# A change to a kernel

A Trainium2 kernel in raw Bass. Each change is traced through the code before it is run; then its result is given, and at the end why.

## The inputs

From the reference program:

~~~python
D_MODEL = 2048
BATCH = 1
SEQ = 256
DEPTH = 1
GRID_W = 64
CTX_LEN = 256
D_MIX = D_MODEL
GDN_HEADS = 8
GDN_DK = 128
GDN_DV = 128
GDN_W = GDN_HEADS * GDN_DV
FOURIER_W = D_MIX - GDN_W
FOURIER_GROUPS = 8
FOURIER_GC = FOURIER_W // FOURIER_GROUPS
CONV_K = 5
CHUNK = 64
D_FF = 5632
N_MOD = 9
RMS_EPS = 1e-6
L2_EPS = 1e-6
DT_MIN = 1e-3
DT_MAX = 1e-1
P_IN = 4 * GDN_W + 4 * GDN_HEADS + FOURIER_W
kernel_name = 'hybrid_gdn_fnet_macaron_prefix'
_drawn_inputs = setup_inputs
def setup_inputs(seed: int = 0) -> dict:
    key = jax.random.key(seed)
    ks = jax.random.split(key, 24)
    f32 = jnp.float32
    nrm = lambda kk, shape, fan: jax.random.normal(kk, shape, f32) * (fan ** -0.5)
    gain = lambda kk, shape: 1.0 + 0.02 * jax.random.normal(kk, shape, f32)
    dt = jnp.exp(jax.random.uniform(ks[14], (DEPTH, 2, GDN_HEADS), f32, math.log(DT_MIN), math.log(DT_MAX)))
    return {
        'x': jax.random.normal(ks[0], (BATCH, SEQ, D_MODEL), f32),
        'c': jax.random.normal(ks[1], (BATCH, D_MODEL), f32),
        'ctx': jax.random.normal(ks[2], (BATCH, CTX_LEN, D_MODEL), f32),
        'c_ctx': jax.random.normal(ks[3], (D_MODEL,), f32),
        'w_mod': 0.5 * nrm(ks[4], (DEPTH, D_MODEL, N_MOD * D_MODEL), D_MODEL),
        'b_mod': 0.02 * jax.random.normal(ks[5], (DEPTH, N_MOD * D_MODEL), f32),
        'g_pre': gain(ks[6], (DEPTH, 3, D_MODEL)),
        'g_post': gain(ks[7], (DEPTH, 3, D_MODEL)),
        'w1_gate': nrm(ks[8], (DEPTH, D_MODEL, D_FF), D_MODEL),
        'w1_up': nrm(ks[9], (DEPTH, D_MODEL, D_FF), D_MODEL),
        'w1_down': nrm(ks[10], (DEPTH, D_FF, D_MODEL), D_FF),
        'w_in': nrm(ks[11], (DEPTH, D_MODEL, P_IN), D_MODEL),
        'conv_w': nrm(ks[12], (DEPTH, CONV_K, 3 * GDN_W), CONV_K),
        'a_log': jnp.log(jax.random.uniform(ks[13], (DEPTH, 2, GDN_HEADS), f32, 1.0, 16.0)),
        'dt_bias': dt + jnp.log(-jnp.expm1(-dt)),
        'g_onorm': gain(ks[15], (DEPTH, GDN_DV)),
        'w_out': nrm(ks[16], (DEPTH, D_MIX, D_MODEL), D_MIX),
        'w2_gate': nrm(ks[17], (DEPTH, D_MODEL, D_FF), D_MODEL),
        'w2_up': nrm(ks[18], (DEPTH, D_MODEL, D_FF), D_MODEL),
        'w2_down': nrm(ks[19], (DEPTH, D_FF, D_MODEL), D_FF),
    }
def setup_inputs(seed=0):
    import zlib
    import numpy as np
    out = dict(_drawn_inputs(seed))
    spreads = {}
    factors = {'c_ctx': 3.379, 'g_pre': 5.954, 'g_post': 7.649, 'g_onorm': 8.0}
    for name, (base, spread) in spreads.items():
        noise = np.random.default_rng([zlib.crc32(name.encode()), seed]).standard_normal(out[name].shape)
        drawn = base * np.exp(spread * noise) if base else spread * noise
        out[name] = __import__('jax').numpy.asarray(drawn.astype(out[name].dtype))
    for name, factor in factors.items():
        out[name] = (out[name] * factor).astype(out[name].dtype)
    return out
~~~

## The kernel

This version passes the check below. Parts that the changes do not touch are left out, as marked.

~~~python
from contextlib import ExitStack
import numpy as np
import concourse.bass as bass
from concourse import mybir
F32 = mybir.dt.float32
F32R = mybir.dt.float32r
ALU = mybir.AluOpType
ACT = mybir.ActivationFunctionType
ds = bass.ds
P = 128
D = 2048
KT = D // P
CTX = 256
SEQ = 256
TOK = CTX + SEQ
DFF = 5632
HEADS = 8
GROUP = 512
ROUNDS = DFF // GROUP
GT = GROUP // P
# ... lines 21 to 31 left out
K_G, K_BETA, K_BG, K_GAMMA, K_KD, K_LASTF, K_LASTB, N_SC = 0, 1, 2, 3, 4, 5, 6, 7
# ... lines 33 to 35 left out
PAT_LAT = "wmm" * 8 + "w" * 4
PAT_B = "w" * 12
PAT_IN = "w" * 4
BOTH_ROWS = 3
LAT_ROWS = 4
# ... lines 41 to 44 left out
        self.iters, self.pattern = iters, pattern
        self.at = [n for n, c in enumerate(pattern) if c == "w"]
        self.mods = [n for n, c in enumerate(pattern) if c == "m"]
# ... lines 48 to 50 left out
S_A2 = Segment(S_A1, LAT_ROWS, PAT_LAT)
# ... lines 52 to 58 left out
S_F2L = Segment(S_F2, 1, PAT_B)
# ... lines 60 to 96 left out
def build_layer(nc, x, c, ctx, c_ctx, w_mod, b_mod, g_pre, g_post, w1_gate, w1_up, w1_down, w_in, conv_w,
                a_log, dt_bias, g_onorm, w_out, w2_gate, w2_up, w2_down, const1, const2, out):
    with ExitStack() as es:
        R_XN = 16512
        R_ACC = R_XN + 65536
        R_H = R_ACC + 32768
# ... lines 103 to 108 left out
        def sb(name, shape, offset, dt=F32):
            size = int(np.prod(shape[1:])) * 4
            assert offset % 32 == 0 and offset + size <= R_END, name
            return nc.alloc_sbuf_tensor_at(name, shape, dt, offset=offset)
# ... lines 113 to 122 left out
        xn = sb("xn", [P, 2, KT, TOK], R_XN, F32R)
        xn2 = sb("xn2", [P, 2, KT, SEQ], R_XN, F32R)
        x_in = sb("x_in", [P, 4, D], R_ACC)
        x_again = sb("x_again", [P, 4, D], R_XN)
        acc = sb("acc", [P, 4, D], R_ACC)
        y2 = sb("y2", [P, 2, D], R_ACC)
        h_parts = sb("h_parts", [P, 2, GT, TOK], R_H, F32R)
        h2_parts = sb("h2_parts", [P, 2, GT, SEQ], R_H, F32R)
        xt = sb("xt", [P, KT, TOK], R_XN + 4 * KT * TOK)
# ... lines 132 to 137 stand in the diff
        st_y, st_x = small("st_y", [P, 4, 4]), small("st_x", [P, 4, 2])
        sum_y, sum_x, ln_y, ln_x, r_y, r_x = (small(n, [P, 4]) for n in ("sum_y", "sum_x", "ln_y", "ln_x", "r_y", "r_x"))
        kv = sb("kv", [P, 2 * HEADS, TOK], R_ACC)
        qzf = sb("qzf", [P, 3 * HEADS, SEQ], R_TMP)
        silu_g = sb("silu_g", [P, 2, TOK], R_TMP)
        h_f32 = sb("h_f32", [P, 2, TOK], R_TMP + 4096)
        tmp = Bump(R_TMP, R_QZ)
        wk = tmp("wk", [P, 4, TOK])
# ... lines 146 to 157 left out
        post_g = cb("post_g", [P, 2, KT])
# ... lines 159 to 173 left out
        ident, ones = c1[:, 0:P], c1[:, P:2 * P]
# ... lines 175 to 211 left out
        xn_f = sb("xn_f", [P, KT, TOK], R_XN)
# ... lines 213 to 217 left out
        dft_t = c2[:, C_DFT + 2 * P:].rearrange("p (f t n) -> p f t n", f=2, t=2)
        HALVES = (slice(0, CHUNK), slice(CHUNK, P))
# ... lines 220 to 226 stand in the diff
            return a[:, n, :] if r == 0 else a[:, 2 * n:2 * n + 2, :]
        def slot_of(n, r):
# ... lines 229 to 233 left out
        def down_bank(tiles, jj, t):
# ... lines 235 to 239 left out
        WIDE_BANKS = (2, 6)
# ... lines 241 to 244 left out
        def both(m):
# ... lines 246 to 261 left out
        ps = es.enter_context(nc.psum_tensor("ps", [P, 8, 512], F32))
        def sem(name):
            return es.enter_context(nc.semaphore(name))
        vec_in, c1_in, x_re, c2_in, out_sem = sem("vec_in"), sem("c1_in"), sem("x_re"), sem("c2_in"), sem("out_sem")
        x_landed = [sem(f"x_landed{n}") for n in range(4)]
        raw_landed = [sem(f"raw_landed{n}") for n in range(RAW_SLOTS)]
        raw_free = [sem(f"raw_free{n}") for n in range(RAW_SLOTS)]
        hi_ready = sem("hi_ready")
        even_ready = sem("even_ready")
        units_done = sem("units_done")
        vecs_T, vecs_ok, c_ok, mod_T, mod_ok, mod_copied = (
            sem("vecs_T"), sem("vecs_ok"), sem("c_ok"), sem("mod_T"), sem("mod_ok"), sem("mod_copied"))
        cpad_zero = sem("cpad_zero")
        ssq_ok, ms_ok, root_ok, rb_ok, x_scaled, xT_ok, xT_used = (
# ... lines 276 to 282 stand in the diff
        in_copied = sem("in_copied")
        g_sum, u_sum = sem("g_sum"), sem("u_sum")
        def chunk_src(w, rows, r0, n_rows, col, n_cols):
            return w[0].rearrange("(k p) n -> p k n", p=P)[:, ds(r0, n_rows), ds(col, n_cols)]
        mod_half, scaled_ctx = sem("mod_half"), sem("scaled_ctx")
        xt_ok, pick_ok, mac_ctx, mod_mm = sem("xt_ok"), sem("pick_ok"), sem("mac_ctx"), sem("mod_mm")
        PER = {
# ... lines 290 to 299 left out
        hs = {k: sem(k) for k in PER}
        center_ok, conv_op, tile_ok, proj_copied, masks_in, const_ok, pz_ok = (
            sem("center_ok"), sem("conv_op"), sem("tile_ok"), sem("proj_copied"), sem("masks_in"), sem("const_ok"),
            sem("pz_ok"))
        early_in = sem("early_in")
        nsq_ok, nss_mm, nln_ok, nr_ok, norm_ok = sem("nsq_ok"), sem("nss_mm"), sem("nln_ok"), sem("nr_ok"), sem("norm_ok")
        out_ok = sem("out_ok")
        ab_sem = {k: sem(k) for k in ("ab_x", "ab_abs", "ab_e", "ab_ln", "ab_w", "ab_r0", "ab_rw", "ab_r", "ab_sp", "ab_m",
                                      "ab_me", "ab_g", "ab_b", "ab_ea", "abT", "abT_ok", "gcum", "gexp", "ab_bg")}
        class Head:
            def __init__(self, eng, h):
                self.eng, self.h = eng, h
            def wait(self, name, n=None):
                self.eng.wait_ge(hs[name], self.h * PER[name] + (PER[name] if n is None else n))
            def last(self, *names):
                self.ago(1, *names)
            def ago(self, back_by, *names):
                if self.h >= back_by:
                    for name in names:
                        self.eng.wait_ge(hs[name], (self.h - back_by + 1) * PER[name])
# ... lines 320 to 323 left out
        def _(sp):
            def load(seg, i, n, src):
# ... lines 326 to 330 left out
                dst = raw[:, slot, :].rearrange("p (k n) -> p k n", k=k)
# ... lines 332 to 386 left out
            sp.wait_ge(hs["vt_mm"], HEADS * PER["vt_mm"])
            sp.wait_ge(hs["s_ok"], HEADS * PER["s_ok"])
            sp.wait_ge(hs["p_ok"], HEADS * PER["p_ok"])
# ... lines 390 to 395 left out
            for n in range(4):
                t, c0 = n // 2, 1024 * (n % 2)
                sp.wait_ge(out_ok, n + 1)
                sp.dma_start(out[0, t * P:(t + 1) * P, c0:c0 + 1024], acc3[:, t, c0:c0 + 1024]).then_inc(out_sem, 16)
            sp.wait_ge(out_sem, 64)
        @block.gpsimd
        def _(pool):
            for n in range(RAW_SLOTS):
                pool.sem_inc(raw_free[n], 1)
            pool.sem_inc(units_done, PART_SLOTS)
            pool.sem_inc(h_ok, 1)
# ... lines 407 to 413 stand in the diff
            pool.wait_ge(mod_ok, 16)
            pool.dma_start(masks4[:].rearrange("p n c -> p (n c)"), const2[:, 0:N_FULL * P]).then_inc(masks_in, 16)
# ... lines 416 to 418 left out
            def strict_beta(a):
                a.last("n_ok")
                nc.gpsimd.tensor_tensor(strict_b[:], every(P_STRICT),
                                        sc_all[:, K_BETA, a.h, :].unsqueeze(2).to_broadcast([P, STEPS, CHUNK]),
                                        ALU.mult).then_inc(hs["sb_ok"], 1)
            pool.wait_ge(units_done, PART_SLOTS + 2 * S_OUT.weight)
            pool.wait_ge(early_in, 16)
# ... lines 426 to 433 stand in the diff
                nc.scalar.preload_act_table_set("natural_log_exp_and_others")
# ... lines 435 to 449 left out
        def mixer_act(act, split_first):
# ... lines 451 to 454 left out
            def transposed(a):
                a.wait("nT_mm")
                a.ago(2, "y_mm", "s_half")
                nc.scalar.activation(flat(n_T[:, a.h % 2]), ps[:, B_B, :], ACT.Copy).then_inc(hs["nT_ok"], 1)
# ... lines 459 to 474 left out
            def fnet_mid(m):
                m.wait("f_a")
                m.last("f_b")
                nc.scalar.activation(flat(f_mid[:]), ps[:, B_A, :], ACT.Copy).then_inc(hs["f_mid_ok"], 1)
# ... lines 479 to 504 left out
            def out_hi(b):
                b.wait("o_n2")
                nc.scalar.activation(flat(xn2[:, 0, b.h:b.h + 1, :]), o_out[:], ACT.Copy).then_inc(hs["o_hi"], 1)
            act.wait_ge(norm_ok, 2 * HEADS)
# ... lines 509 to 538 left out
        def _(act):
            def split_hi(seg, i, j, b):
# ... lines 541 to 545 left out
                if b == 0:
                    act.wait_ge(raw_landed[slot], 16 * (lap + 1) + 16 * (len(seg.pattern) // RAW_SLOTS) * i)
# ... lines 548 to 557 stand in the diff
                nc.scalar.activation(sq_junk[:, n % 4, :], src, ACT.Square, accum_out=column).then_inc(sq_ok, 1)
            def last_squares(r, N, G, a, j):
                tiles = N // P
                for t in range(tiles):
                    act.wait_ge(down_added, added(G, N) + (tiles * j + t if tiles == 4 else j) + 2)
                    square(SQ_Y[r] + tiles * j + t, a[:, t, 512 * j:512 * j + 512], st_y[:, t, j:j + 1])
            def ffn_round(seg, i, G, N, gpart, row=None, last=False, j0=0, sums=None, early=False):
                ubase = PART_SLOTS + 2 * (seg.weight + j0) + 2 * len(seg.at) * i
                for u in range(24):
                    if u in (8, 16):
                        s = u // 8 - 1
# ... lines 569 to 574 stand in the diff
                        s = u // 12
                        act.wait_ge(h_ok, 2 * G + s + 1)
                        if N == SEQ:
                            act.wait_ge(g_sum, 2 * (G - ROUNDS) + s + 1)
                            gate_in = silu_g[:, :, 0:N]
                        else:
                            act.wait_ge(units_done, ubase + u)
                            gate_in = ps[:, 4 * s:4 * s + 2, 0:N]
                        nc.scalar.activation(silu_g[:, :, 0:N], gate_in, ACT.Silu).then_inc(silu_ok, 1)
                        if sums is not None and s == 1:
                            nc.scalar.preload_act_table_set("natural_log_exp_and_others")
                    if row is not None and u == 20:
# ... lines 587 to 600 stand in the diff
            def first_copy(q, r):
                p = S_ST.pos + S_ST.mods[8 * q + 4 * r + 3]
# ... lines 603 to 605 left out
                nc.scalar.activation(mod_row_st[:, r, :], ps[:, 6 + r, :], ACT.Copy).then_inc(mod_copied, 1)
            def first_round():
# ... lines 608 to 611 left out
                for u in range(16):
                    if u in (4, 8):
                        s = u // 4 - 1
                        act.wait_ge(h_ok, s + 2)
                        nc.scalar.activation(h_parts[:, 0, 2 * s:2 * s + 2, :], h_f32[:], ACT.Copy).then_inc(h_hi, 1)
# ... lines 617 to 625 left out
            act.dma_start(vec_rows[:, V_BMOD:V_BMOD + N_MOD, :],
                          b_mod[0].rearrange("(v k p) -> k v p", p=P, k=KT)).then_inc(vec_in, 16)
# ... lines 628 to 707 left out
            def conv_silu(n):
                act.wait_ge(conv_op, conv_total(n))
                s0 = 2 * (n % 2)
                if n < KV_PAIRS:
                    dst, src = kv[:, 2 * n:2 * n + 2, :], cv[:, s0:s0 + 2, :]
                else:
                    t = 2 * (n - KV_PAIRS)
                    dst, src = qzf[:, t:t + 2, :], cv[:, s0:s0 + 2, 0:SEQ]
                nc.scalar.activation(dst, src, ACT.Silu).then_inc(tile_ok, 1)
            def evict(n, N):
                bank = pair_bank(n)
# ... lines 719 to 746 left out
            for n, (seg, i, pr) in enumerate(PROJ):
                N = TOK if n < KV_PAIRS else SEQ
                if n == KV_PAIRS:
                    act.wait_ge(xn_ok, 2 * KT)
# ... lines 751 to 770 left out
            def split_first():
                act.wait_ge(hs["p_ok"], HEADS * PER["p_ok"])
                act.wait_ge(hs["qg_ok"], HEADS)
                act.wait_ge(hs["vt_mm"], HEADS * PER["vt_mm"])
                for b in range(2):
                    unit = 2 * S_OUT.weight + b
                    act.wait_ge(raw_landed[S_OUT.pos % RAW_SLOTS], 16 * (S_OUT.pos // RAW_SLOTS + 1))
                    nc.scalar.activation(parts[:, unit % PART_SLOTS, 0, :],
                                         raw[:, S_OUT.pos % RAW_SLOTS, b * UNIT:(b + 1) * UNIT],
                                         ACT.Copy).then_inc(hi_ready, 1)
            mixer_act(act, split_first)
# ... lines 782 to 789 stand in the diff
            norms(1, 2, xn2, lambda b: split_hi(S_F2, 0, 1, b))
            ffn_round(S_F2, 0, ROUNDS, SEQ, h2_parts, early=True)
            with act.Fori(1, S_F2.iters) as i:
                ffn_round(S_F2, i, i + ROUNDS, SEQ, h2_parts)
            ffn_round(S_F2L, 0, 2 * ROUNDS - 1, SEQ, h2_parts, last=True, sums=(2, acc3))
            inv_root(6, 2, sum_y, ln_y, r_y)
        def gates_dve(dve, part):
# ... lines 797 to 808 left out
            if part == 3:
                dve.wait_ge(A["ab_r0"], 1)
                dve.wait_ge(A["ab_rw"], 1)
                nc.vector.tensor_tensor(ab_e, ab_e, ab_w, ALU.mult).then_inc(A["ab_r"], 1)
# ... lines 813 to 817 left out
            if part == 4:
                dve.wait_ge(A["ab_sp"], 1)
                dve.wait_ge(A["ab_ea"], 1)
                nc.vector.tensor_scalar(ab_x, ab_x, ealog[:, 0:1], -1.0, ALU.mult, ALU.mult).then_inc(A["ab_g"], 1)
                dve.wait_ge(A["ab_me"], 1)
                nc.vector.tensor_tensor(ab_e, ab_ln, ab_w, ALU.mult).then_inc(A["ab_b"], 1)
            if part == 5:
                dve.wait_ge(A["abT"], 1)
                for n in range(2):
                    tr = ps[:, 7, 256 * n:256 * n + 256].rearrange("p (s a h) -> p a h s", a=4, h=HEADS)
                    for half in range(2):
                        rows = slice(64 * half, 64 * half + 64)
# ... lines 830 to 837 left out
        def mixer_dve(dve, split_first):
# ... lines 839 to 915 left out
            def fnet_lo(m):
                m.wait("f_hi")
                row = flat(xn2[:, 0, m.h + HEADS:m.h + HEADS + 1, :]).bitcast(F32)
# ... lines 919 to 1044 left out
        def _(dve):
# ... lines 1046 to 1079 left out
            def first_round():
                ubase = PART_SLOTS + 2 * S_R0.weight
                for u in range(16):
                    if u in (4, 8):
# ... lines 1084 to 1086 left out
                        nc.vector.tensor_tensor(h_f32[:], silu_g[:], ps[:, 4 + 2 * s:6 + 2 * s, :], ALU.mult)\
                            .then_inc(h_ok, 1)
                        dve.wait_ge(h_hi, s + 1)
                        nc.vector.tensor_tensor(h_parts[:, 1, 2 * s:2 * s + 2, :], h_f32[:],
                                                h_parts[:, 0, 2 * s:2 * s + 2, :].bitcast(F32), ALU.subtract)\
                            .then_inc(h_split, 1)
                    split_lo(S_R0, 0, u // 2 + 1, u % 2)
                    if u >= 8 and u % 2:
                        j = (u - 9) // 2
                        for t in range(4):
                            if t < 3:
                                dve.wait_ge(down_tile, 3 * j + t + 1)
                            else:
# ... lines 1100 to 1110 stand in the diff
                        .then_inc(y_scaled, 1)
            def ffn_round(seg, i, G, N, gpart, a, row=None, last=False, j0=0, per=0, k0=0, rows=None, early=False):
                ubase = PART_SLOTS + 2 * (seg.weight + j0) + 2 * len(seg.at) * i
                for u in range(24):
                    if u in (4, 12) and N == SEQ:
                        s = u // 12
                        dve.wait_ge(units_done, ubase + u)
                        dve.wait_ge(h_ok, 2 * G + s + 1)
                        nc.vector.tensor_reduce(silu_g[:, :, 0:N], halves(4 * s), axis=mybir.AxisListType.X, op=ALU.add).then_inc(g_sum, 1)
                    if u in (8, 16):
# ... lines 1121 to 1123 left out
                        if N == SEQ:
                            nc.vector.tensor_reduce(h_f32[:, :, 0:N], halves(up), axis=mybir.AxisListType.X, op=ALU.add).then_inc(u_sum, 1)
                            dve.wait_ge(u_sum, 2 * (G - ROUNDS) + s + 1)
# ... lines 1127 to 1129 left out
                        dve.wait_ge(silu_ok, 2 * G + s + 1)
                        nc.vector.tensor_tensor(h_f32[:, :, 0:N], silu_g[:, :, 0:N], up_in, ALU.mult).then_inc(h_ok, 1)
                        dve.wait_ge(h_hi, 2 * G + s + 1)
# ... lines 1133 to 1135 left out
                    if u < 16 and u % 2 < per:
                        k = k0 + per * (u // 2) + u % 2
# ... lines 1138 to 1152 stand in the diff
                                    if e == 0:
                                        dve.wait_ge(down_tile, tiles_done(G, N) + j // 2 + 1)
                                    else:
                                        dve.wait_ge(units_done, ubase + u + 1)
                                    cols = slice(512 * (j - 1 + e), 512 * (j + e))
                                    bank = WIDE_BANKS[e]
                                    nc.vector.tensor_tensor(a[:, :, cols], a[:, :, cols], ps[:, bank:bank + 2, :],
                                                            ALU.add).then_inc(down_added, 1)
                            continue
                        for t in range(tiles):
                            if t < tiles - 1:
                                dve.wait_ge(down_tile, tiles_done(G, N) + (tiles - 1) * j + t + 1)
# ... lines 1165 to 1170 left out
            def first_place(q, r):
                dve.wait_ge(mod_T, 2 * q + r + 1)
                cols = slice(4 * q, 4 * q + 4)
# ... lines 1174 to 1181 left out
            def place_mod(row):
                dve.wait_ge(mod_T, row + 7)
# ... lines 1184 to 1200 left out
            nc.vector.tensor_copy(vecT[:].rearrange("p a b -> p (a b)"), ps[:, 6, 0:N_VEC * KT]).then_inc(vecs_ok, 1)
# ... lines 1202 to 1217 left out
            def coefs(r):
                for s in range(1 if r else 0, 2):
                    nc.vector.scalar_tensor_tensor(post_g[:, s, :], modT[:, 3 * r + 2, s, :], (0.5, 1.0, 0.5)[r],
                                                   vecT[:, V_GPOST + r, :], ALU.mult, ALU.mult).then_inc(coef_ok, 1)
                    if r < 2:
                        nc.vector.scalar_tensor_tensor(pre_a[:, s, :], modT[:, 3 * r + 4, s, :], 1.0,
                                                       vecT[:, V_GPRE + r + 1, :], ALU.add, ALU.mult).then_inc(coef_ok, 1)
            def v_of(k):
# ... lines 1226 to 1229 left out
                for s in range(2):
                    nc.vector.tensor_scalar(wk[:, k % 2, s * CTX:(s + 1) * CTX],
                                            xt[:, k, s * CTX:(s + 1) * CTX],
                                            pre_a[:, s, k:k + 1], modT[:, 0, s, k:k + 1],
                                            ALU.mult, ALU.add).then_inc(v_ok, 1)
# ... lines 1235 to 1254 left out
            with dve.Fori(0, S_A2.iters - 1) as i:
                ffn_round(S_A2, i, i + 7, TOK, h_parts, acc, i + 5, per=2)
            coefs(0)
            ffn_round(S_A2, S_A2.iters - 1, ROUNDS - 1, TOK, h_parts, acc, S_A2.iters + 4, per=2, rows=0)
# ... lines 1259 to 1261 left out
            def residual(r, num, a, resid, dst_rows, done):
                for n in range(2 * num):
                    t, cols = n // 2, slice(1024 * (n % 2), 1024 * (n % 2) + 1024)
# ... lines 1265 to 1273 stand in the diff
                residual(r, num, a, resid, rows_of(r), x_ok)
                next_units(0)
                total(st_x[:, 0:num, :], sum_x[:, 0:num], SQ_X[r] + 2 * num)
                dve.wait_ge(rb_ok, 3 + 2 * r)
                nc.vector.tensor_tensor(rdiag[:, 0:num, :], ident.unsqueeze(1).to_broadcast([P, num, P]),
                                        r_x[:, 0:num].unsqueeze(2).to_broadcast([P, num, P]), ALU.mult)\
# ... lines 1280 to 1285 left out
                for n in range(0, 4 * num, 2):
# ... lines 1287 to 1289 left out
                    for h in range(2):
                        k, s = half_of(r, n + 1, h)
                        nc.vector.tensor_scalar(wk[:, (n + 1) % 4, SEQ * h:SEQ * h + SEQ],
                                                ps[:, item_bank(n + 1), SEQ * h:SEQ * h + SEQ],
                                                pre_a[:, s, k:k + 1], modT[:, 3 * (r + 1), s, k:k + 1],
                                                ALU.mult, ALU.add).then_inc(v_dv, 1)
# ... lines 1296 to 1300 left out
            def conv(n, q):
# ... lines 1302 to 1306 left out
                for e in range(2):
                    bank, slot = pair_bank(n) + e, 2 * (n % 2) + e
# ... lines 1309 to 1311 left out
                    for span in range(0 if n < KV_PAIRS else 1, 2):
# ... lines 1313 to 1322 left out
                        nc.vector.scalar_tensor_tensor(o, s_, tap, o, ALU.mult, ALU.add).then_inc(conv_op, 1)
                        pos += 1
            def norm_scale(h):
# ... lines 1326 to 1328 left out
                nc.vector.tensor_tensor(k2, k2, r_k, ALU.mult).then_inc(norm_ok, 1)
                dve.wait_ge(nr_ok, 2 * h + 2)
                nc.vector.tensor_tensor(qzf[:, h, :], qzf[:, h, :], r_q, ALU.mult).then_inc(norm_ok, 1)
# ... lines 1332 to 1347 left out
            norm_scale(HEADS - 1)
            coefs(1)
            mixer_dve(dve, lambda: split_first(S_OUT))
            for q in range(4):
# ... lines 1352 to 1361 stand in the diff
            ffn_round(S_F2, 0, ROUNDS, SEQ, h2_parts, acc3, early=True)
            with dve.Fori(1, S_F2.iters) as i:
# ... lines 1364 to 1371 stand in the diff
            residual(2, 2, acc3, y2, [acc3[:, 0, :], acc3[:, 1, :]], out_ok)
        def gates_pe(pe, part):
# ... lines 1374 to 1394 left out
        def mixer_pe(pe):
            def mm(o, lhsT, rhs, start=True, stop=True):
                return nc.tensor.matmul(o, lhsT, rhs, start=start, stop=stop)
# ... lines 1398 to 1446 left out
            def gamma_rows(m, a):
# ... lines 1448 to 1450 left out
                for c_ in range(LSTEPS):
                    g1 = sc_all[:, K_G, m.h, 4 + c_:5 + c_].to_broadcast([P, P])
# ... lines 1453 to 1498 left out
            def solve_w(m):
# ... lines 1500 to 1502 left out
                for s in range(STEPS):
                    for half, c_ in enumerate((s, high_block(back(s)))):
                        rows = HALVES[half]
# ... lines 1506 to 1508 left out
            def solve_v(m, g):
# ... lines 1510 to 1512 left out
                for s in range(4 * g, 4 * g + 4):
                    for half, c_ in enumerate((s, high_block(back(s)))):
                        rows = HALVES[half]
# ... lines 1516 to 1631 left out
        def _(pe):
            def mm(o, lhsT, rhs, start, stop):
                return nc.tensor.matmul(o, lhsT, rhs, start=start, stop=stop)
# ... lines 1635 to 1697 left out
            def transpose_mod(row):
                pe.wait_ge(mod_copied, row + 7)
# ... lines 1700 to 1702 left out
            def down_unit(seg, i, j, jj, b, G, N, hp, first=False):
                slot = unit_ready(seg, i, j, b)
                tiles = N // P
                again = 1 if tiles == 4 else 2
                pe.wait_ge(h_split, 2 * G + b + 1)
                if jj == 0 and b == 0:
                    if first:
                        pe.wait_ge(h_ok, 2 * G + 3)
                    pe.wait_ge(silu_ok, 2 * G + 2)
                for t in range(tiles):
                    o = ps[:, down_bank(tiles, jj, t), :]
                    if jj >= again and b == 0:
                        pe.wait_ge(down_added, added(G, N) + tiles * (jj - again) + t + 2)
# ... lines 1716 to 1725 left out
            def wide_down(seg, i, j, jp, k, G, hp):
                slot = unit_ready(seg, i, j, k % 2)
                pe.wait_ge(h_split, 2 * G + k // 2 + 1)
                if jp == 0 and k == 0:
                    pe.wait_ge(silu_ok, 2 * G + 2)
                for e in range(2):
                    if jp and k == 0:
                        pe.wait_ge(down_added, added(G, SEQ) + e + 2)
                    for t in range(2):
                        o = ps[:, WIDE_BANKS[e] + t, :]
                        h_hi_, h_lo_ = hp[:, 0, k, P * t:P * t + P], hp[:, 1, k, P * t:P * t + P]
                        w_hi, w_lo = (parts[:, slot, x_, 512 * e:512 * e + 512] for x_ in range(2))
                        mm(o, h_hi_, w_hi, k == 0, False)
                        mm(o, h_hi_, w_lo, False, False)
                        last = mm(o, h_lo_, w_hi, False, k == GT - 1)
# ... lines 1741 to 1755 stand in the diff
                if turned[r] == 0:
                    pe.wait_ge(rdiag_ok, r + 1)
                for n in range(turned[r], upto):
                    if n >= 6:
                        m = n - 6
                        pe.wait_ge(v_dv if m % 2 else v_ok, (VD_AT if m % 2 else V_AT)[r] + 2 * (m // 2 + 1))
                    o = ps[:, item_bank(n), :]
                    for e in range(4):
                        k, t = (n, e) if r == 0 else (2 * n + e // 2, e % 2)
                        last = mm(o[:, P * e:P * e + P], src[t][:, P * k:P * k + P], rdiag[:, t, :], True, True)
                    last.then_inc(xT_ok, 1)
                turned[r] = max(turned[r], upto)
            def first_round():
                pe.wait_ge(mod_ok, 9)
                pe.wait_ge(mod_copied, 8)
                for j in range(4):
                    for b in range(2):
                        wide_unit(S_R0, 0, j, b, ((4, 5), (6, 7))[j // 2], TOK, xn)
# ... lines 1774 to 1780 stand in the diff
                    if j == 0:
                        pe.wait_ge(h_ok, 2 * G + 1)
                    if j == 2:
                        pe.wait_ge(down_added, added(G, N) + 1)
                    if j == 4 and mods is not None:
                        pe.wait_ge(mod_ok, mods)
                    if j == 6:
                        pe.wait_ge(silu_ok, 2 * G + 1)
# ... lines 1789 to 1795 stand in the diff
                    for b in range(2):
                        if N == SEQ:
# ... lines 1798 to 1808 stand in the diff
                        transpose_mod(row)
            pe.wait_ge(c1_in, 16)
            pe.wait_ge(vec_in, 16 * 9)
            for v in range(N_VEC):
                nc.tensor.transpose(ps[:, 6, v * KT:(v + 1) * KT], vec_rows[:, v, :], c1[0:KT, 0:KT])
            for t in range(TAPS):
                o = N_VEC * KT + 24 * t
# ... lines 1816 to 1843 left out
            with pe.Fori(0, S_A1.iters) as i:
                for half in range(2):
                    ffn_round(S_A1, i, 2 * i + 1 + half, TOK, xn, h_parts, i + 9, i + 2 if half else None,
# ... lines 1847 to 1855 stand in the diff
                pe.wait_ge(nsq_ok, 2 * h + 1)
                mm(ps[:, 6, :], ones, spare(h % 2), True, True).then_inc(nss_mm, 1)
                pe.wait_ge(nsq_ok, 2 * h + 2)
                mm(ps[:, 7, 0:SEQ], ones, spare(2)[:, h % 2, :], True, True).then_inc(nss_mm, 1)
            lat = xn[:, :, :, CTX:TOK]
            for n, (seg, i, pr) in enumerate(PROJ):
                N, a = (TOK, xn) if n < KV_PAIRS else (SEQ, lat)
# ... lines 1863 to 1865 left out
                elif was >= CONV_PAIRS:
                    pe.wait_ge(proj_copied, was - CONV_PAIRS + 1)
# ... lines 1868 to 1874 stand in the diff
                        gates_pe(pe, 0)
                    if (n, uu) == (11, 0):
                        gates_pe(pe, 1)
                    v = 4 * (n - Z_PAIRS) + uu
# ... lines 1879 to 1890 left out
            pe.wait_ge(hs["o_lo"], HEADS)
            pe.wait_ge(hs["f_lo"], HEADS)
            for q in range(4):
                if q >= 2:
                    pe.wait_ge(y_scaled, YS_AT[1] + q - 1)
                for u in range(8):
                    slot = unit_ready(S_OUT, q, u // 2, u % 2)
                    for t in range(2):
                        o = ps[:, 2 * (q % 2) + t, :]
                        for kk in range(2):
                            k = 2 * u + kk
                            a_hi, a_lo = xn2[:, 0, k, P * t:P * t + P], xn2[:, 1, k, P * t:P * t + P]
                            w_hi, w_lo = (parts[:, slot, e, 512 * kk:512 * kk + 512] for e in range(2))
                            mm(o, a_hi, w_hi, k == 0, False)
# ... lines 1905 to 1918 stand in the diff
def kernel(**inputs):
    import concourse.bacc as _bacc
# ... lines 1921 to 1923 left out
    for name in _INS:
        a = np.ascontiguousarray(inputs[name])
        arrays[f"in_{name}"] = a
        args.append(nc.dram_tensor(f"in_{name}", a.shape, mybir.dt.from_np(a.dtype), kind="ExternalInput").ap())
# ... lines 1928 to 1934 left out
~~~

## The check

Each version is built for the chip and then run in the instruction-level simulator with its race detector on. The run must end, and the outputs must be finite and agree with the reference within bounds. A version can fail by a data race, a semaphore race, a deadlock, NaN or inf, wrong values, a read of memory that it has not written, or a refusal by the build. The simulator fills memory that was never written with NaN and refuses most reads of bytes that still belong to an earlier tile.

## Change 1, to the kernel above

~~~diff
--- before.py
+++ after.py
@@ -132,6 +132,8 @@
         x1 = sb("x1", [P, 2, D], R_H)
         acc3 = sb("acc3", [P, 2, D], R_ACC + 16384)
         gr = sb("gr", [P, 2, D], R_XN + 32768)
+        gr_mid = sb("gr_mid", [P, D], R_ACC + 16384)
+        gain_rows = nc.dram_tensor("gain_rows", [4, D], F32, kind="Internal").ap()
         sq_junk = sb("sq_junk", [P, 4, 512], R_XN + 49152)
         sq_wide = sb("sq_wide", [P, 2, 1024], R_XN + 49152)
         small = Bump(R_XN + 57344, R_ACC)
@@ -220,7 +222,7 @@
         SQ_Y, SQ_X = (0, 24, 36), (16, 32)
         X_AT, XT_AT, XN_AT, VH_AT = (0, 8), (16, 32), (16, 32), (16, 32)
         V_AT, VD_AT = (32, 48), (0, 16)
-        GR_AT, YS_AT = (0, 8, 12), (0, 8, 12)
+        GR_AT, YS_AT = (32, 48, 64), (0, 8, 12)
         def item_bank(n):
             return 2 + n % 6
         def item(a, r, n):
@@ -276,7 +278,7 @@
             sem("ssq_ok"), sem("ms_ok"), sem("root_ok"), sem("rb_ok"), sem("x_scaled"), sem("xT_ok"), sem("xT_used"))
         v_ok, v_dv, v_hi, xn_ok = sem("v_ok"), sem("v_dv"), sem("v_hi"), sem("xn_ok")
         sq_ok, x_ok, rdiag_ok = sem("sq_ok"), sem("x_ok"), sem("rdiag_ok")
-        gr_mm, gr_ok = sem("gr_mm"), sem("gr_ok")
+        row_out, gr_ok = sem("row_out"), sem("gr_ok")
         coef_ok, y_scaled, ln_ok, acc3_zero = sem("coef_ok"), sem("y_scaled"), sem("ln_ok"), sem("acc3_zero")
         silu_ok, h_ok, h_hi, h_split, down_tile, down_added = (
             sem("silu_ok"), sem("h_ok"), sem("h_hi"), sem("h_split"), sem("down_tile"), sem("down_added"))
@@ -407,7 +409,18 @@
             pool.sem_inc(down_added, 1)
             pool.sem_inc(in_copied, 2)
             pool.sem_inc(mod_ok, 1)
+            def gain_out(n, s, coefs_done):
+                pool.wait_ge(coef_ok, coefs_done)
+                pool.dma_start(gain_rows[n].rearrange("(k p) -> p k", p=P), post_g[:, s, :],
+                               allow_slow_non_contiguous=True).then_inc(row_out, 16)
+            def gain_in(n, dst):
+                pool.wait_ge(row_out, 16 * (n + 1))
+                pool.dma_start(dst, gain_rows[n:n + 1, :].to_broadcast([P, D])).then_inc(gr_ok, 16)
+            gain_out(0, 0, 4)
+            gain_out(1, 1, 4)
             pool.wait_ge(units_done, PART_SLOTS + 2 * S_KV.weight - 8)
+            gain_in(0, gr[:, 0, :])
+            gain_in(1, gr[:, 1, :])
             for t in range(4):
                 src = (ctx if t < 2 else x)[0, (t % 2) * P:(t % 2 + 1) * P, :]
                 pool.dma_start(x_again[:, t, :], src).then_inc(x_re, 16)
@@ -426,8 +439,13 @@
             pool.wait_ge(ab_sem["abT_ok"], 4)
             for h in range(HEADS):
                 strict_beta(Head(pool, h))
-            pool.wait_ge(hs["vt_mm"], HEADS * PER["vt_mm"])
+            gain_out(2, 1, 6)
+            pool.wait_ge(hs["qk_mm"], HEADS)
+            gain_in(2, gr_mid[:])
+            pool.wait_ge(y_scaled, YS_AT[2])
             nc.gpsimd.memset(acc3[:], 0.0).then_inc(acc3_zero, 1)
+            gain_out(3, 1, 7)
+            gain_in(3, gr[:, 0, :])
         def gates_act(act, part):
             A = ab_sem
             if part == 0:
@@ -548,10 +566,6 @@
                 act.wait_ge(units_done, unit + 1 + 2 * len(seg.at) * i)
                 nc.scalar.activation(parts[:, unit % PART_SLOTS, 0, :], raw[:, slot, b * UNIT:(b + 1) * UNIT],
                                      ACT.Copy).then_inc(hi_ready, 1)
-            def rows_out(n, r, s, q):
-                act.wait_ge(gr_mm, GR_AT[r] + n + 1)
-                nc.scalar.activation(gr[:, s, 512 * q:512 * q + 512], ps[:, (0, 4, 0)[r] + (n % 2 if r != 1 else n), :],
-                                     ACT.Copy).then_inc(gr_ok, 1)
             def square(n, src, column):
                 if n >= 4:
                     act.wait_ge(sq_ok, n - 3)
@@ -569,6 +583,9 @@
                         act.wait_ge(h_ok, 2 * G + s + 2)
                         nc.scalar.activation(gpart[:, 0, 2 * s:2 * s + 2, :], h_f32[:, :, 0:N],
                                              ACT.Copy).then_inc(h_hi, 1)
+                    if sums is not None and u in ((18, 20, 22), (), (20,))[sums[0]]:
+                        for j in ((u - 18) // 2,) if sums[0] == 0 else (0, 1):
+                            last_squares(sums[0], N, G, sums[1], j)
                     if not (last and u >= 22) and not (early and u < 2):
                         split_hi(seg, i, j0 + u // 2 + 1, u % 2)
                     if u in (4, 12):
@@ -587,14 +604,6 @@
                         act.wait_ge(mod_mm, row - 1)
                         act.wait_ge(mod_ok, row + 7)
                         nc.scalar.activation(mod_row[:], ps[:, 7, :], ACT.Copy).then_inc(mod_copied, 1)
-                    if sums is not None and u >= 16:
-                        r, a = sums
-                        j, b = (u - 16) // 2, u % 2
-                        if b == 0:
-                            for s in range(N // SEQ):
-                                rows_out(j * (N // SEQ) + s, r, s, j)
-                        elif j > r // 2:
-                            last_squares(r, N, G, a, j - 1 - r // 2)
                 if sums is not None:
                     for j in range(3 - sums[0] // 2, 4):
                         last_squares(sums[0], N, G, sums[1], j)
@@ -782,8 +791,6 @@
             for q in range(4):
                 for u in range(8):
                     split_hi(S_OUT, q, u // 2 + 1, u % 2)
-                    if q == 0 and u >= 3 and u < 7:
-                        rows_out(u - 3, 1, 0, u - 3)
                 act.wait_ge(units_done, PART_SLOTS + 2 * S_OUT.weight + 8 * (q + 1))
                 for t in range(2):
                     square(SQ_Y[1] + 2 * q + t, ps[:, 2 * (q % 2) + t, :], st_y[:, t, q:q + 1])
@@ -1100,11 +1107,11 @@
                                 dve.wait_ge(units_done, ubase + u + 1)
                             nc.vector.tensor_copy(acc[:, t, 512 * j:512 * j + 512], ps[:, down_bank(4, j, t), :])\
                                 .then_inc(down_added, 1)
-            def scale_rows(r, N, a, j):
+            def scale_rows(r, N, a, j, pairs=None):
                 tiles = N // P
                 cols = slice(512 * j, 512 * j + 512)
-                for s in range(tiles // 2):
-                    dve.wait_ge(gr_ok, GR_AT[r] + (tiles // 2) * j + s + 1)
+                for s in range(tiles // 2) if pairs is None else pairs:
+                    dve.wait_ge(gr_ok, GR_AT[r])
                     dve.wait_ge(sq_ok, SQ_Y[r] + tiles * j + 2 * s + 2)
                     nc.vector.tensor_tensor(a[:, 2 * s:2 * s + 2, cols], a[:, 2 * s:2 * s + 2, cols],
                                             gr[:, s, cols].unsqueeze(1).to_broadcast([P, 2, 512]), ALU.mult)\
@@ -1138,15 +1145,14 @@
                         if k == 0 and row is not None:
                             dve.wait_ge(mod_mm, row - 2)
                         mac(seg, i, k, k, per == 1)
+                    if rows is not None and u in ((18, 20, 22), (), (20,))[rows]:
+                        for j in ((u - 18) // 2,) if rows == 0 else (0, 1):
+                            scale_rows(rows, N, a, j)
                     if not (last and u >= 22) and not (early and u < 2):
                         split_lo(seg, i, j0 + u // 2 + 1, u % 2)
                     if u >= 16 and u % 2:
                         j, tiles = (u - 17) // 2, N // P
                         cols = slice(512 * j, 512 * j + 512)
-                        if rows == 0 and j:
-                            scale_rows(rows, N, a, j - 1)
-                        if rows == 2 and j > 1:
-                            scale_rows(rows, N, a, j - 2)
                         if tiles == 2:
                             if j % 2:
                                 for e in range(2):
@@ -1265,9 +1271,11 @@
                     nc.vector.scalar_tensor_tensor(dst_rows[t][:, cols], a[:, t, cols], r_y[:, t:t + 1],
                                                    resid[:, t, cols], ALU.mult, ALU.add).then_inc(done, 1)
             def norms(r, num, a, resid, dst, next_units):
+                if r == 0:
+                    scale_rows(0, TOK, a, 3, (0,))
                 total(st_y[:, 0:num, :], sum_y[:, 0:num], SQ_Y[r] + 4 * num)
                 if r == 0:
-                    scale_rows(0, TOK, a, 3)
+                    scale_rows(0, TOK, a, 3, (1,))
                     dve.wait_ge(x_re, 64)
                 dve.wait_ge(y_scaled, YS_AT[r + 1])
                 dve.wait_ge(rb_ok, 2 + 2 * r)
@@ -1352,10 +1360,10 @@
                 for u in range(8):
                     split_lo(S_OUT, q, u // 2 + 1, u % 2)
                 cols = slice(512 * q, 512 * q + 512)
-                dve.wait_ge(gr_ok, GR_AT[1] + q + 1)
+                dve.wait_ge(gr_ok, GR_AT[1])
                 dve.wait_ge(sq_ok, SQ_Y[1] + 2 * q + 2)
                 nc.vector.tensor_tensor(y2[:, :, cols], ps[:, 2 * (q % 2):2 * (q % 2) + 2, :],
-                                        gr[:, 0, cols].unsqueeze(1).to_broadcast([P, 2, 512]), ALU.mult)\
+                                        gr_mid[:, cols].unsqueeze(1).to_broadcast([P, 2, 512]), ALU.mult)\
                     .then_inc(y_scaled, 1)
             norms(1, 2, y2, x1, xn2, lambda b: split_lo(S_F2, 0, 1, b))
             dve.wait_ge(acc3_zero, 1)
@@ -1364,8 +1372,8 @@
                 ffn_round(S_F2, i, i + ROUNDS, SEQ, h2_parts, acc3)
             coefs(2)
             ffn_round(S_F2L, 0, 2 * ROUNDS - 1, SEQ, h2_parts, acc3, last=True, rows=2)
+            scale_rows(2, SEQ, acc3, 2)
             total(st_y[:, 0:2, :], sum_y[:, 0:2], SQ_Y[2] + 8)
-            scale_rows(2, SEQ, acc3, 2)
             scale_rows(2, SEQ, acc3, 3)
             dve.wait_ge(y_scaled, YS_AT[2] + 4)
             dve.wait_ge(rb_ok, 6)
@@ -1741,15 +1749,6 @@
                     if k == GT - 1 and e == 0:
                         last.then_inc(down_tile, 1)
                 last.then_inc(units_done, 1)
-            def rows_of_gain(n, r, s, q):
-                bank = (0, 4, 0)[r] + (n % 2 if r != 1 else n)
-                pe.wait_ge(coef_ok, (4, 6, 7)[r])
-                if r != 1 and n >= 2:
-                    pe.wait_ge(gr_ok, GR_AT[r] + n - 1)
-                for c in range(4):
-                    g1 = post_g[:, s if r == 0 else 1, 4 * q + c:4 * q + c + 1].to_broadcast([P, P])
-                    last = mm(ps[:, bank, P * c:P * c + P], g1, ident, True, True)
-                last.then_inc(gr_mm, 1)
             turned = [0, 0]
             def turn(r, upto):
                 src = rows_of(r)
@@ -1774,7 +1773,7 @@
                 for j in range(4):
                     for b in range(2):
                         down_unit(S_R0, 0, 4 + j, j, b, 0, TOK, h_parts, True)
-            def ffn_round(seg, i, G, N, a, hp, mods=None, row=None, j0=0, both=False, last_of=None, follow=None):
+            def ffn_round(seg, i, G, N, a, hp, mods=None, row=None, j0=0, both=False, follow=None):
                 for j in range(8):
                     s = j // 4
                     kind = (j // 2) % 2
@@ -1789,7 +1788,7 @@
                     banks = (((0, 1), (2, 3)), ((4, 5), (0, 1)))[s][kind]
                     for b in range(2):
                         if follow is not None and j < 2:
-                            turn(1, min(KT // 2, 2 * (2 * j + b + 1) + 4))
+                            turn(1, min(KT // 2, 2 * (2 * j + b + 1) + 6))
                             pe.wait_ge(xn_ok, follow + 2 * (2 * j + b + 1))
                         wide_unit(seg, i, j0 + j, b, banks, N, a, N == SEQ)
                 for j in range(4):
@@ -1798,11 +1797,6 @@
                             wide_down(seg, i, j0 + 8 + j, j // 2, 2 * (j % 2) + b, G, hp)
                         else:
                             down_unit(seg, i, j0 + 8 + j, j, b, G, N, hp)
-                        if last_of is not None and b == 0:
-                            if j == 0:
-                                pe.wait_ge(h_ok, 2 * G + 3)
-                            for s in range(N // SEQ):
-                                rows_of_gain(j * (N // SEQ) + s, last_of, s, j)
                     if j == 0 and row is not None:
                         mod_reduce(seg, i, row, both)
                     if j == 2 and row is not None:
@@ -1847,9 +1841,8 @@
                               12 * half, True)
             with pe.Fori(0, S_A2.iters - 1) as i:
                 ffn_round(S_A2, i, i + 7, TOK, xn, h_parts, i + 12, i + 5)
-            ffn_round(S_A2, S_A2.iters - 1, ROUNDS - 1, TOK, xn, h_parts, S_A2.iters + 11, S_A2.iters + 4, last_of=0)
+            ffn_round(S_A2, S_A2.iters - 1, ROUNDS - 1, TOK, xn, h_parts, S_A2.iters + 11, S_A2.iters + 4)
             pe.wait_ge(down_added, 1 + 16 * ROUNDS)
-            pe.wait_ge(gr_ok, 8)
             def norm_sums(h):
                 if h:
                     pe.wait_ge(nln_ok, 2 * h)
@@ -1868,7 +1861,7 @@
                 bank = pair_bank(n)
                 for uu in range(4):
                     if n == 0:
-                        turn(0, min(KT, 4 * (uu + 1) + 4))
+                        turn(0, min(KT, 4 * (uu + 1) + 6))
                         pe.wait_ge(xn_ok, XN_AT[0] + 4 * (uu + 1))
                     wide_unit(seg, i, 2 * pr + uu // 2, uu % 2, (bank, bank + 1), N, a)
                     if (n, uu) == (10, 1):
@@ -1905,14 +1898,11 @@
                             mm(o, a_hi, w_lo, False, False)
                             last = mm(o, a_lo, w_hi, False, k == KT - 1)
                     last.then_inc(units_done, 1)
-                    if q == 0 and u < 4:
-                        rows_of_gain(u, 1, 1, u)
-            pe.wait_ge(gr_ok, GR_AT[1] + 4)
             pe.wait_ge(y_scaled, YS_AT[1] + 4)
             ffn_round(S_F2, 0, ROUNDS, SEQ, xn2, h2_parts, follow=XN_AT[1])
             with pe.Fori(1, S_F2.iters) as i:
                 ffn_round(S_F2, i, i + ROUNDS, SEQ, xn2, h2_parts)
-            ffn_round(S_F2L, 0, 2 * ROUNDS - 1, SEQ, xn2, h2_parts, last_of=2)
+            ffn_round(S_F2L, 0, 2 * ROUNDS - 1, SEQ, xn2, h2_parts)
     return nc
 _INS = ["x", "c", "ctx", "c_ctx", "w_mod", "b_mod", "g_pre", "g_post", "w1_gate", "w1_up", "w1_down", "w_in",
         "conv_w", "a_log", "dt_bias", "g_onorm", "w_out", "w2_gate", "w2_up", "w2_down"]
~~~

### Trace

1. Hunks in order.
- Buffers: `gr_mid` [P, D] at R_ACC+16384 (8192 bytes) and the DRAM tensor `gain_rows` [4, D] are new.
- `GR_AT` becomes (32, 48, 64). `gr_mm` is replaced by `row_out`.
- Pool queue: `gain_out` stores a column set of `post_g` to DRAM (+16 on `row_out`). `gain_in` loads it broadcast into `gr` or `gr_mid` (+16 on `gr_ok`). The `acc3` memset moves behind `y_scaled`.
- Act: `rows_out` is removed and the squares move to u = 18, 20, 22 (r 0) or u = 20 (r 2).
- DVE: `scale_rows` moves likewise and gains `pairs`. The S_OUT scaling reads `gr_mid`.
- PE: `rows_of_gain` and its waits are removed. The `turn` lookahead goes from 4 to 6.

2. `coef_ok` counts. `coefs(0)` runs s = 0, 1 with two increments each, giving 4. `coefs(1)` runs s = 1 with two, giving 6. `coefs(2)` gives one more, 7. `gain_out(…, 4)`, `(2, 1, 6)` and `(3, 1, 7)` fit.

3. Are the `gr` bytes free at the first `gain_in`? `gr` covers R_XN+32768 to +49152, inside `xn`. The gate is `units_done >= PART_SLOTS + 2*S_KV.weight - 8`. The last eight units are the four down columns times two, so every gate and up matmul that reads `xn` has completed. The existing `x_again` load takes `xn`'s other half under the same gate. The new `xn` written in `norms(0)` comes after `y_scaled >= 8`, which follows every read of `gr` for r = 0. Free.

4. Is `gr_ok` sound? Loads 0 and 1 raise it to 32, and r = 0 readers wait for 32, the whole total. Load 2 is issued after `qk_mm`, well behind that wait, and its reader waits for 48. Load 3 is issued after `y_scaled >= 12`, which is incremented after the wait for 48, and its reader waits for 64. Each wait needs every increment issued so far, so partial counts cannot mislead it.

5. The same question for `row_out`. On the Pool queue stand, back to back, `gain_out(0, 0, 4)` and `gain_out(1, 1, 4)`. Neither waits for the other: both waits are `coef_ok >= 4`, and the second passes at once. So two DMAs, each worth +16 in pieces, are in flight on one semaphore. The next line waits on `units_done`, which counts PE work and says nothing about these stores.
   Then `gain_in(0, …)` does `pool.wait_ge(row_out, 16 * (0 + 1))`, that is 16 out of a possible 32. The Trainium skill's page "DMA: Bandwidth & Descriptors" states that each of the 16 engines posts its own +1 and that two DMAs in flight sharing a semaphore let the lower wait pass on the later DMA's early completions; the same queue gives no order. For example, 10 increments of store 0 and 6 of store 1 give 16 with six engines' share of row 0 not landed. The load then reads `gain_rows[0]` while it is still being written.
   Does any other edge close it? No instruction between consumes store 0's completion. The long matmul round makes it unlikely in time, but it is not an ordering. The suspicion stands.

6. Later uses of `row_out`: `gain_in(1)` waits for 32, the full count. `gain_out(2)` is issued after that, and `gain_in(2)` waits for 48 with one store in flight. `gain_out(3)` likewise, at 64. Only n = 0 is exposed.

7. Are `post_g` rewrites safe against the store reads? `coefs(1)` runs on DVE after `gr_ok >= 32`, which follows `row_out >= 32`. `coefs(2)` follows `gr_ok >= 48`. Both ordered.

8. `gr_mid` against `kv`. `kv` tiles are 2048 bytes, so `gr_mid` covers tiles 8 to 11, and the tile numbering suggests v heads 0 to 3. The old gate of the memset was `vt_mm`; the load now waits for `hs["qk_mm"] >= HEADS`. Whether that increment follows the reads of those tiles on PE, and whether PER is 1, lies in lines left out. PE completes matmuls in order, so head 7's product would trail heads 0 to 3 in an ordinary head loop. No fault can be shown here.

9. The memset of `acc3` covers `gr_mid`, and waits for `y_scaled >= 12`: 8 from r = 0 (four columns, two pairs) plus 4 from S_OUT, each after a read of `gr_mid`. `y2` ends at R_ACC+16384, so it is untouched. DVE waits for `acc3_zero` after `norms(1)`, while Pool needs only increments made earlier. No cycle.

10. Squares and scaling. For r = 0, DVE adds column j at u = 17 + 2j and Act squares it at u = 18 + 2j, so j = 0, 1, 2 fall in the loop and j = 3 after it. For r = 2, the wide adds come at u = 19 (columns 0, 1) and u = 23 (2, 3). Act squares 0 and 1 at u = 20, then `range(2, 4)`. DVE's `scale_rows` follows in the same order. In `norms(0)` the split pairs (0,) and (1,) still make 8 `y_scaled`. The final order `scale_rows(2, …, 2)` before `total` changes only the issue place.

11. `turn` lookahead. Items use banks 2 + n % 6, and items from n = 6 wait on `v_ok` or `v_dv` of item n − 6 before they overwrite its bank. Six in flight fills six banks exactly. Those waits depend on DVE and Act alone, not on a later PE instruction. In `ffn_round`, `xn_ok` reaches its full count by j = 1, b = 1, before banks 2 and 3 are taken at j = 2.

12. Removed PE waits on `gr_ok` guarded banks 0, 1 and 4 to 7 against Act's copies of gain rows. Both the writes and the copies are gone, so nothing is left to guard. `pe.wait_ge(down_added, 1 + 16 * ROUNDS)` and `pe.wait_ge(y_scaled, YS_AT[1] + 4)` remain.

13. Weighing. The fault in step 5 holds on every schedule as an ordering defect: a wait for 16 that either of two unordered stores can meet. It comes early, and a race detector should report it as a semaphore race; the dependent load of `gain_rows[0]` would be the data-race form of the same thing. The remaining risk is step 8's unseen gate. The forecast is failure by a semaphore race, with some doubt whether the detector treats same-queue DMAs as ordered.

Verdict before the run: it fails with a semaphore race (chance of passing: 27 in 100).

### Result

The version failed with a semaphore race.

~~~text
SemaphoreRace: Pool (I-975) waits for semaphore $141 row_out >= 16, which can be met by Pool (I-970) (incremented it to 16) and also by Pool (I-972) (incremented it to 32): on hardware the wait may pass after either.
~~~

## Trying a fix

Step 5 found this fault: I-975 is the wait in `gain_in(0, ...)`, and I-970 and I-972 are the stores of `gain_out(0, 0, 4)` and `gain_out(1, 1, 4)`. The first load has to wait for `row_out` 32, the total of both; waits 48 and 64 already count everything issued.

~~~diff
--- before.py
+++ after.py
@@ -415,5 +415,5 @@
                                allow_slow_non_contiguous=True).then_inc(row_out, 16)
             def gain_in(n, dst):
-                pool.wait_ge(row_out, 16 * (n + 1))
+                pool.wait_ge(row_out, 16 * max(n + 1, 2))
                 pool.dma_start(dst, gain_rows[n:n + 1, :].to_broadcast([P, D])).then_inc(gr_ok, 16)
             gain_out(0, 0, 4)
~~~

The waits become 32, 32, 48 and 64, and each equals the total of all stores issued so far, so no lone store can meet one. Both stores need only `coef_ok` 4, so the larger count adds no cycle. The remaining risk is a second fault behind the first: the `qk_mm` gate of `gr_mid` over `kv` rests on left-out lines, and so does the free state of the `gr` bytes. Passing is the likelier outcome. Chance of passing: 77 in 100.

The patched version passed the check.

The pass confirms that waiting for both early stores removes the reported race and that no second fault stood behind it in the simulator; the patched version was not run on a chip. The patch cures the fault. It gives up only the chance to load row 0 while store 1 is still in flight. The waits for 48 and 64 were already full sums, so no other wait on `row_out` needs mending.

## Why change 1 failed

The deciding rule is on the Trainium skill's page "DMA: Bandwidth & Descriptors": the sixteen engines finish independently, and two DMAs in flight on one semaphore can fill a lower count between them. Before the change no gain row went through DRAM: `rows_of_gain` built it on PE, and `gr_mm` ordered the copy behind it. A chip could load `gain_rows[0]` before all of it has landed and scale by stale values. The matmul work in between makes that improbable in time, but no order forbids it; not run.

The trace in hindsight. Steps 5 and 6 decided it and hold: the `units_done` wait proves nothing about the stores, and only n = 0 is exposed.

The result settles the doubt in step 13 whether the checker orders DMAs of one queue: it did not order these two stores. The data race on `gain_rows[0]` named there was not reported.

Step 8 rested on left-out lines for `qk_mm`. Step 11 did so for what `v_ok` and `v_dv` wait on. The patched version keeps both the `qk_mm` gate and the deeper `turn`, and passed; that settles them for the simulator only.

To carry over. When a change puts several DMAs on one completion semaphore, check at each wait that every increment it does not count is ordered after the wait, or after the increments that it counts. Where neither holds, a wait for the first 16 of 32 proves neither transfer complete, even when both were issued from the same queue.
